# A change to a kernel

A Trainium2 kernel in raw Bass. Each change is traced through the code before it is run; then its result is given, and at the end why.

## The inputs

From the reference program:

~~~python
D_MODEL = 1024
BATCH = 1
SEQ = 1024
DEPTH = 1
D_MIX = D_MODEL
D_REC = D_MIX // 2
N_REC_BLOCKS = 8
REC_BLOCK = D_REC // N_REC_BLOCKS
CONV_WIDTH = 4
RGLRU_C = 8.0
D_ATT = D_MIX - D_REC
HEAD_DIM = 64
N_HEADS = D_ATT // HEAD_DIM
Q_BLOCK = 128
D_IN_PROJ = 2 * D_REC + 3 * D_ATT + N_HEADS
N_EXPERTS = 32
TOP_K = 4
D_EXPERT = D_MODEL
SWIGLU_LIMIT = 7.0
SWIGLU_ALPHA = 1.702
EXPERT_BLOCK = 128
EPS = 1e-6
kernel_name = "hybrid_rglru_fox_moe_layer"
_drawn_inputs = setup_inputs
def setup_inputs(seed: int = 0) -> dict:
    key = jax.random.key(seed)
    ks = jax.random.split(key, 24)
    f32 = jnp.float32
    L = DEPTH
    def nrm(k, shape, scale):
        return jax.random.normal(k, shape, f32) * scale
    a0 = jax.random.uniform(ks[9], (L, D_REC), f32, 0.9, 0.999)
    sig = a0 ** (1.0 / RGLRU_C)
    rg_lambda = jnp.log(sig) - jnp.log1p(-sig)
    return {
        "x": nrm(ks[0], (BATCH, SEQ, D_MODEL), 1.0),
        "ln1_w": 1.0 + nrm(ks[1], (L, D_MODEL), 0.02),
        "w_in": nrm(ks[2], (L, D_MODEL, D_IN_PROJ), D_MODEL ** -0.5),
        "conv_w": nrm(ks[3], (L, CONV_WIDTH, D_REC), CONV_WIDTH ** -0.5),
        "conv_b": nrm(ks[4], (L, D_REC), 0.02),
        "w_rg_a": nrm(ks[5], (L, N_REC_BLOCKS, REC_BLOCK, REC_BLOCK), REC_BLOCK ** -0.5),
        "b_rg_a": nrm(ks[6], (L, D_REC), 0.02),
        "w_rg_i": nrm(ks[7], (L, N_REC_BLOCKS, REC_BLOCK, REC_BLOCK), REC_BLOCK ** -0.5),
        "b_rg_i": nrm(ks[8], (L, D_REC), 0.02),
        "rg_lambda": rg_lambda,
        "b_forget": jax.random.uniform(ks[10], (L, N_HEADS), f32, 1.0, 4.0),
        "q_norm_w": 1.0 + nrm(ks[11], (L, HEAD_DIM), 0.02),
        "k_norm_w": 1.0 + nrm(ks[12], (L, HEAD_DIM), 0.02),
        "rec_out_norm_w": 1.0 + nrm(ks[13], (L, D_REC), 0.02),
        "attn_out_norm_w": 1.0 + nrm(ks[14], (L, D_ATT), 0.02),
        "w_out": nrm(ks[15], (L, D_MIX, D_MODEL), D_MIX ** -0.5),
        "ln2_w": 1.0 + nrm(ks[16], (L, D_MODEL), 0.02),
        "w_router": nrm(ks[17], (L, D_MODEL, N_EXPERTS), D_MODEL ** -0.5),
        "b_router": nrm(ks[18], (L, N_EXPERTS), 0.01),
        "w_gate_up": nrm(ks[19], (L, N_EXPERTS, D_MODEL, 2 * D_EXPERT), D_MODEL ** -0.5),
        "b_gate_up": nrm(ks[20], (L, N_EXPERTS, 2 * D_EXPERT), 0.02),
        "w_down": nrm(ks[21], (L, N_EXPERTS, D_EXPERT, D_MODEL), D_EXPERT ** -0.5),
        "b_down": nrm(ks[22], (L, N_EXPERTS, D_MODEL), 0.02),
    }
def setup_inputs(seed=0):
    import zlib
    import numpy as np
    out = dict(_drawn_inputs(seed))
    spreads = {}
    factors = {'b_rg_a': 4.714,
     'b_rg_i': 4.983,
     'q_norm_w': 2.759,
     'k_norm_w': 2.759,
     'b_gate_up': 6.825,
     'b_down': 7.832}
    for name, (base, spread) in spreads.items():
        noise = np.random.default_rng([zlib.crc32(name.encode()), seed]).standard_normal(out[name].shape)
        drawn = base * np.exp(spread * noise) if base else spread * noise
        out[name] = __import__('jax').numpy.asarray(drawn.astype(out[name].dtype))
    for name, factor in factors.items():
        out[name] = (out[name] * factor).astype(out[name].dtype)
    return out
~~~

## The kernel

This version passes the check below. Parts that the changes do not touch are left out, as marked.

~~~python
from contextlib import ExitStack
import concourse.bass as bass
from concourse import mybir
P = 128
D = 1024
S = 1024
T = S // P
KT = D // P
DR = 512
CT = DR // P
H, HD = 8, 64
TAPS = 4
E_, TOPK = 32, 4
CHUNK = 256
NB = CHUNK // P
# ... lines 16 to 20 left out
ITEMS = E_ + TOPK * S // CHUNK
# ... lines 22 to 27 left out
AX = mybir.AxisListType
# ... lines 29 to 33 left out
        self.eng, self.sem, self.n = eng, sem, 0
# ... lines 35 to 38 left out
def stage_a(nc, m, a):
    with ExitStack() as ctx:
        def at(name, shape, dt, off):
            return nc.alloc_sbuf_tensor_at("A_" + name, shape, dt, offset=m.base + off)
        def sem(name):
            m.done_sems.append(nc.alloc_semaphore(name="A_" + name))
            return m.done_sems[-1]
        def psum(name, shape):
            return ctx.enter_context(nc.psum_tensor("A_" + name, shape, F32))
# ... lines 48 to 52 left out
        w_hi = [at(f"w_hi{i}", [P, KT, P], F32R, o + 4 * KIB * (3 + i)) for i in range(2)]
# ... lines 54 to 131 left out
        block = ctx.enter_context(nc.Block())
# ... lines 133 to 192 left out
        def _(act):
            step = Chain(act, act_step)
            def split_hi(n):
                act.wait_ge(w_in_s[n % 3], 16 * (n // 3 + 1))
                if n < 16:
                    if n >= 2:
                        act.wait_ge(proj_s, n - 1)
                    act.activation(w_hi[n % 2][:], w_st[n % 3][:], ACT.Copy).then_inc(whi_s, 1)
# ... lines 201 to 234 left out
            def recur(c):
# ... lines 236 to 240 left out
                for b in range(2):
                    r, o_ = slice(b * HD, (b + 1) * HD), (b + 1) % 2 * HD
# ... lines 243 to 323 left out
        def _(dve):
            step = Chain(dve, dve_step)
            def split_lo(n):
                dve.wait_ge(whi_s, n + 1)
                hi = w_hi[n % 2][:] if n < 16 else v_hi[:, :, (n - 16) * P:(n - 15) * P]
                lo = w_lo[n % 2][:] if n < 16 else v_lo[:, :, (n - 16) * P:(n - 15) * P]
                dve.tensor_tensor(lo, w_st[n % 3][:], f32(hi), ALU.subtract).then_inc(wlo_s, 1)
# ... lines 331 to 352 left out
            def h_part(g):
                half, k = g // KT, g % KT
                dve.wait_ge(h_hi_s, g + 1)
                dve.scalar_tensor_tensor(out=h_lo[:, k, half * 512:(half + 1) * 512], in0=p_g[g % 2][:, g // 2 % 2, :],
                                         scalar=ln1[:, k:k + 1], in1=f32(h_hi[:, k, half * 512:(half + 1) * 512]),
                                         op0=ALU.mult, op1=ALU.subtract).then_inc(h_lo_s, 1)
# ... lines 359 to 408 left out
            for n in range(16):
# ... lines 410 to 435 left out
                elif n == 10:
                    log1p_exp(T * H, 2)
                    dve.tensor_tensor(m.logf[:], z, zlog, ALU.subtract).then_inc(logf_s, 1)
# ... lines 439 to 466 left out
            dve.tensor_tensor(rs[:], rs[:], rs_b[0:NR, :], ALU.subtract).then_inc(rest_s, 1)
            dve.wait_ge(mid_s, 1)
            dve.tensor_tensor(rs_b[64:64 + NR, :], rs[:], rs_b[32:32 + NR, :], ALU.subtract).then_inc(rest_s, 1)
            dve.wait_ge(c_hi_s, 1)
            dve.tensor_tensor(c_row[:], c_row[:], m.c_b[0:H, :], ALU.subtract).then_inc(c_rest, 1)
            dve.wait_ge(c_mid_s, 1)
            step(dve.tensor_tensor(m.c_b[64:64 + H, :], c_row[:], m.c_b[32:32 + H, :], ALU.subtract))
# ... lines 474 to 476 left out
        def _(pe):
            def three(out, hi, lo, xhi, xlo, first, last):
                pe.matmul(out, hi, xhi, start=first, stop=False)
                pe.matmul(out, hi, xlo, start=False, stop=False)
                return pe.matmul(out, lo, xhi, start=False, stop=last)
# ... lines 482 to 495 left out
            def project(n, half, k):
                r = slice(half * 512, (half + 1) * 512)
                return three(p_in[n % 2][:, half, :], w_hi[n % 2][:, k, :], w_lo[n % 2][:, k, :],
# ... lines 499 to 535 left out
            def gates(c):
# ... lines 537 to 542 left out
                for half in range(2):
                    for g, w in enumerate((wa, wi)):
                        for b in range(2):
                            r, o_ = slice(b * HD, (b + 1) * HD), (b + g) % 2 * HD
# ... lines 547 to 574 left out
            for n in range(2, 16):
                project_all(n)
                if n <= 8 and n % 2 == 0:
                    gates(n // 2 - 1)
# ... lines 579 to 591 left out
            for t in range(T):
                if t >= 4:
                    pe.wait_ge(v_act, t - 3)
                for k in range(KT):
                    r = slice(t * P, (t + 1) * P)
# ... lines 597 to 604 left out
def stage_b(nc, m, a):
    with ExitStack() as ctx:
        def at(name, shape, dt, off):
            return nc.alloc_sbuf_tensor_at("B_" + name, shape, dt, offset=m.base + off)
        def sem(name):
            return ctx.enter_context(nc.semaphore("B_" + name))
# ... lines 611 to 620 left out
        p_s = [ctx.enter_context(nc.psum_tensor(f"B_p_s{i}", [P, S], F32)) for i in range(2)]
        p_t = ctx.enter_context(nc.psum_tensor("B_p_t", [P, S], F32))
        p_o = [ctx.enter_context(nc.psum_tensor(f"B_p_o{i}", [P, DR], F32)) for i in range(2)]
# ... lines 624 to 644 left out
        def rows_of(q, side):
            i = blocks[q][side]
            return slice(i * P, (i + 1) * P)
        def out_at(side):
            return 2 * P * side
        def home_of(n):
            return p_o[1] if n % 4 >= 2 else p_t
# ... lines 652 to 655 left out
        def spread_home(h):
            if h < 2:
                return [p_s[h][:, 0:512], p_s[h][:, 512:S]]
            return [p_t[:, 0:512], p_t[:, 512:S]] if h % 2 == 0 else [p_o[0][:], p_o[1][:]]
        block = ctx.enter_context(nc.Block())
# ... lines 661 to 669 left out
        def _(pe):
# ... lines 671 to 680 left out
            def score_pair(n):
# ... lines 682 to 688 left out
                for c0 in range(0, L, 512):
                    c1 = min(c0 + 512, L)
                    for e in range(2):
                        r = slice(e * HD, (e + 1) * HD)
# ... lines 693 to 828 left out
        def _(dve):
# ... lines 830 to 835 left out
            def subtract(n):
# ... lines 837 to 846 left out
                dve.tensor_tensor_reduce(out=tile_of(n)[:, 0:L], in0=p_s[n % 2][:, 0:L], in1=c_key[:, h, 0:L],
                                         scale=1.0, scalar=-3.0e38, op0=ALU.subtract, op1=ALU.max,
# ... lines 849 to 876 left out
            subtract(0)
            subtract(1)
            key_rows(4)
            subtract(2)
            subtract(3)
# ... lines 882 to 884 left out
            for u in range(NU):
                n = 4 * u
                inverse(n + 2)
                if u + 1 < NU:
                    subtract(n + 4)
                    subtract(n + 5)
# ... lines 891 to 893 left out
                if u + 1 < NU:
                    subtract(n + 6)
                    subtract(n + 7)
# ... lines 897 to 902 left out
                if u % 2 and u // 2 < KT - 2:
                    k = u // 2
                    dve.wait_ge(wo_hi_s, k + 1)
                    dve.tensor_tensor(m.wo_lo[:, k, :], wo_raw[:, k, :], f32(m.wo_hi[:, k, :]),
                                      ALU.subtract).then_inc(wo_lo_s, 1)
# ... lines 908 to 911 left out
def stage_c(nc, m, a):
    with ExitStack() as ctx:
        def at(name, shape, dt, off):
            return nc.alloc_sbuf_tensor_at("C_" + name, shape, dt, offset=m.base + off)
        def sem(name):
            return ctx.enter_context(nc.semaphore("C_" + name))
# ... lines 918 to 931 left out
        p_m = [ctx.enter_context(nc.psum_tensor(f"C_p_m{i}", [P, 512], F32)) for i in range(2)]
        p_o = [ctx.enter_context(nc.psum_tensor(f"C_p_o{i}", [P, D], F32)) for i in range(2)]
        p_l = [ctx.enter_context(nc.psum_tensor(f"C_p_l{i}", [P, E_], F32)) for i in range(2)]
# ... lines 935 to 943 left out
        block = ctx.enter_context(nc.Block())
# ... lines 945 to 969 left out
        def _(pool):
            step = Chain(pool, pool_step)
            pool.wait_ge(mix_lo_s, CT)
            for ap, pattern, base, mult in ((m.iota_e, [[1, E_]], 0, 0), (m.iota_lo, [[1, P], [0, GROUP]], 0, 0),
                                            (m.iota_hi, [[1, NB * (ITEMS + 1)], [0, GROUP]], 0, 0),
                                            (m.row_no, [[P, T], [0, TOPK]], 1, 1),
                                            (m.spare, [[0, ITEMS + 1], [P, NB]], S, 1), (m.item_no, [[0, 1]], 0, 1),
                                            (m.limit, [[-FINE, NV + 1]], WIDTHS[1] + FINE, 0),
                                            (m.fulls, [[CHUNK, S // CHUNK]], CHUNK, 0)):
# ... lines 979 to 984 left out
            step(pool.memset(m.limit[:, 0:1], float(CHUNK)))
# ... lines 986 to 990 left out
        def _(act):
# ... lines 992 to 1000 left out
            for g in range(2 * CT):
                c, half = g % CT, g // CT
                r = slice(half * 512, (half + 1) * 512)
# ... lines 1004 to 1022 left out
        def _(dve):
            step = Chain(dve, dve_step)
            for c in range(CT):
                dve.wait_ge(mix_hi_s, c + 1)
                dve.tensor_tensor(mix_lo[:, c, :], m.rec[:, c, :], f32(mix_hi[:, c, :]), ALU.subtract).then_inc(mix_lo_s, 1)
            for half in range(2):
                r = slice(half * 512, (half + 1) * 512)
# ... lines 1030 to 1033 left out
                if half == 0:
                    for i in range(2):
                        k = KT - 2 + i
                        dve.wait_ge(wo_hi_s, i + 1)
                        dve.tensor_tensor(m.wo_lo[:, k, :], wo_raw[:, k, :], f32(m.wo_hi[:, k, :]),
                                          ALU.subtract).then_inc(wo_lo_s, 1)
                for c in range(CT):
                    dve.wait_ge(mix_hi_s, CT + 4 * half + c + 1)
                    dve.tensor_tensor(mix_lo[:, CT + c, r], m.att[:, c, r], f32(mix_hi[:, CT + c, r]),
                                      ALU.subtract).then_inc(mix_lo_s, 1)
            dve.wait_ge(in_s, 48)
            def logits(t):
# ... lines 1046 to 1048 left out
                q = slice(TOPK * t, TOPK * (t + 1))
# ... lines 1050 to 1054 left out
                step(dve.tensor_reduce(m.chosen_b[:, t, :], m.picked[:, q, :].rearrange("p k e -> p e k"), AX.X, ALU.max))
# ... lines 1056 to 1075 left out
        def _(pe):
            def part(t, ks):
                r = slice(t * P, (t + 1) * P)
                for half in range(2):
                    w = slice(half * 512, (half + 1) * 512)
# ... lines 1081 to 1141 left out
def stage_d(nc, m, a):
    NI = ITEMS + 1
    SLOTB = NB * NI
# ... lines 1145 to 1149 left out
    with ExitStack() as ctx:
# ... lines 1151 to 1163 left out
        def sem(name):
            return ctx.enter_context(nc.semaphore("D_" + name))
        ex, esum = at("ex", [P, T, TOPK], F32), at("esum", [P, T], F32)
        cnt, full, rem = (at(n, [P, E_], F32) for n in ("cnt", "full", "rem"))
        four = at("four", [P, S // CHUNK, E_], F32)
# ... lines 1169 to 1186 left out
        p_pos = ctx.enter_context(nc.psum_tensor("D_p_pos", [P, T, E_], F32))
        p_cnt = ctx.enter_context(nc.psum_tensor("D_p_cnt", [P, E_], F32))
        p_row = ctx.enter_context(nc.psum_tensor("D_p_row", [P, SLOTB], F32))
        p_gate = ctx.enter_context(nc.psum_tensor("D_p_gate", [P, 2, SLOTB], F32))
        p_b = ctx.enter_context(nc.psum_tensor("D_p_b", [P, 32, E_], F32))
        p_eid = ctx.enter_context(nc.psum_tensor("D_p_eid", [P, P], F32))
        p_warm = ctx.enter_context(nc.psum_tensor("D_p_warm", [P, 4 * P], F32))
# ... lines 1194 to 1196 left out
        bias_in, bias_mm, bias_s = sem("bias_in"), sem("bias_mm"), sem("bias_s")
        eid_s, eid_mm, items_s = sem("eid_s"), sem("eid_mm"), sem("items_s")
        rows_in_s, zeroed, idx_s = sem("rows_in_s"), sem("zeroed"), sem("idx_s")
        block = ctx.enter_context(nc.Block())
        @block.sync
        def _(sp):
# ... lines 1203 to 1205 left out
            e = sp.value_load(m.items[0:1, 0:1], min_val=0, max_val=E_ - 1)
# ... lines 1207 to 1209 left out
        def _(pool):
# ... lines 1211 to 1214 left out
            pool.tensor_copy(m.first_idx[:], m.rows_in[:, 0:NB]).then_inc(idx_s, 1)
            pool.wait_ge(idx_s, 1)
            for b in range(NB):
                pool.indirect_dma_start(m.first_rows[:, b, :], None, m.h2_d,
                                        bass.IndirectOffsetOnAxis(ap=m.first_idx[:, b:b + 1], axis=0),
                                        bounds_check=token_max, oob_is_err=False).then_inc(m.gathered, 16)
        @block.scalar
        def _(act):
# ... lines 1223 to 1225 left out
            act.activation(m.bias[:], p_b[:, 0:24, :].rearrange("p j e -> p e j"), ACT.Copy).then_inc(bias_s, 1)
        @block.vector
        def _(dve):
            step = Chain(dve, dve_step)
            dve.tensor_tensor(ex[:], m.top8[:, :, 0:TOPK], m.top8[:, :, 0:1].to_broadcast([P, T, TOPK]),
                              ALU.subtract).then_inc(gap_s, 1)
            dve.wait_ge(pos_mm, 1)
            step(dve.tensor_copy(cnt[:], p_cnt[:]))
            step(dve.tensor_tensor(four[:], cnt[:].unsqueeze(1).to_broadcast([P, S // CHUNK, E_]),
                                   m.fulls[:].unsqueeze(2).to_broadcast([P, S // CHUNK, E_]), ALU.is_ge))
            step(dve.tensor_reduce(full[:], four[:].rearrange("p q e -> p e q"), AX.X, ALU.add))
            step(dve.scalar_tensor_tensor(out=rem[:], in0=full[:], scalar=-float(CHUNK), in1=cnt[:],
# ... lines 1238 to 1240 left out
            step(dve.tensor_tensor(kind[:], over[:, 1:NV + 1, :], over[:, 0:NV, :], ALU.subtract))
# ... lines 1242 to 1248 left out
            step(dve.tensor_reduce(eid[:], over[:, 0:NV, :].rearrange("p v e -> p (v e)"), AX.X, ALU.add))
# ... lines 1250 to 1252 left out
            step(dve.tensor_scalar(full_rows[:], full[:], float(CHUNK), None, ALU.mult))
            step(dve.tensor_tensor(start[:], upto[:], share[:], ALU.subtract))
            step(dve.tensor_scalar(base_full[:], start[:, 0, :], float(CHUNK), None, ALU.mult))
            step(dve.tensor_tensor(start[:, 0, :], start[:, 0, :], full[:], ALU.add))
            step(dve.tensor_tensor(start[:], start[:], kind[:], ALU.mult))
            step(dve.tensor_reduce(jump[:], start[:].rearrange("p v e -> p e v"), AX.X, ALU.add))
            step(dve.scalar_tensor_tensor(out=jump[:], in0=jump[:], scalar=float(CHUNK), in1=base_full[:],
                                          op0=ALU.mult, op1=ALU.subtract))
            step(dve.tensor_tensor(jump[:], jump[:], full_rows[:], ALU.subtract))
# ... lines 1262 to 1271 left out
            step(dve.tensor_reduce(dest[:], slot_of[:], AX.X, ALU.add))
# ... lines 1273 to 1282 left out
            for g in range(0, NG, BATCH):
                at_g = slice(g, g + BATCH)
# ... lines 1285 to 1289 left out
            step(dve.tensor_reduce(esum[:], ex[:], AX.X, ALU.add))
# ... lines 1291 to 1299 left out
            step(dve.tensor_tensor(ex_lo[:], ex_q, ex_hi[:], ALU.subtract))
            for g in range(0, NG, BATCH):
                at_g = slice(g, g + BATCH)
# ... lines 1303 to 1312 left out
            step(dve.scalar_tensor_tensor(out=m.gates[:], in0=p_gate[:, 0, :], scalar=1.0 / UP, in1=low_part[:],
# ... lines 1314 to 1352 left out
def stage_e(nc, m, a, fast):
    SW, SX = (2.0 ** 8, 2.0 ** 4) if fast else (1.0, 2.0 ** 12)
    S1 = SW * SX
# ... lines 1356 to 1358 left out
    tag = "E" if fast else "G"
    NC = 12
    NG = 8
    CW = 256
    RI = 4
    RING = 6
    NP = 4
    FREE = 2
# ... lines 1367 to 1370 left out
    with ExitStack() as ctx:
        def at(name, shape, dt, off):
            return nc.alloc_sbuf_tensor_at(tag + "_" + name, shape, dt, offset=m.base + off)
        def sem(name):
            return ctx.enter_context(nc.semaphore(tag + "_" + name))
        w_st = m.w_st if fast else [at(f"w_st{i}", [P, KT, 2 * CW], F32, 16 * KIB * i) for i in range(NSLOT)]
        o = 16 * NSLOT
        if fast:
            hi_at, lo_at = [o + 4 * i for i in range(RI)] + [180, 184], [o + 4 * (RI + i) for i in range(RI)] + [194, 198]
            w_hi = [at(f"w_hi{i}", [P, KT, CW], F16, hi_at[i] * KIB) for i in range(RING)]
            w_lo = [at(f"w_lo{i}", [P, KT, CW], F16, lo_at[i] * KIB) for i in range(RING)]
        o += 8 * RI
        if fast:
            x_hi, x_lo = (at(n, [P, KT, CHUNK], F16, (o + 4 * i) * KIB) for i, n in enumerate(("x_hi", "x_lo")))
        else:
            x_f = at("x_f", [P, KT, CHUNK], F32, o * KIB)
        o += 8
        a_f = at("a_f", [P, KT, CHUNK], F32, o * KIB)
        if fast:
            a_hi, a_lo = (at(n, [P, KT, CHUNK], F16, (o + 4 * i) * KIB) for i, n in enumerate(("a_hi", "a_lo")))
        rows = at("rows", [P, NB, D], F32, 144 * KIB)
        y_t = at("y_t", [P, KT, CHUNK], F32, 152 * KIB)
        y_rows = at("y_rows", [P, NB, D], F32, 160 * KIB)
        gate, sig, up = ([at(f"{n}{i}", [P, 2, CHUNK], F32, (168 + 4 * q + 2 * i) * KIB) for i in range(2)]
                         for q, n in enumerate(("gate", "sig", "up")))
        bias = at("bias", [P, 24], F32, 202 * KIB)
        gates = at("gates", [P, NB], F32, 202 * KIB + 128)
        idx_in = at("idx_in", [P, NB], U32, 202 * KIB + 192)
        idx_out = at("idx_out", [P, NB], U32, 202 * KIB + 256)
        total, total_all, peak, peak_min = (at(n, [P, NC], F32, 203 * KIB + 64 * i)
                                            for i, n in enumerate(("total", "total_all", "peak", "peak_min")))
        warm = at("warm", [P, 1], F32, 202 * KIB + 704)
        out_of = at("out_of", [P, 4], F32, 202 * KIB + 512)
        ln2 = at("ln2", [P, KT], F32, 202 * KIB + 576)
        ln2_peak = at("ln2_peak", [P, 1], F32, 202 * KIB + 640)
        p_g, p_u, p_d, p_t = ([ctx.enter_context(nc.psum_tensor(f"{tag}_{n}{i}", [P, 2, 256], F32)) for i in range(2)]
                              for n in ("p_g", "p_u", "p_d", "p_t"))
        w_in = m.w_in if fast else [sem(f"w_in{i}") for i in range(NSLOT)]
        hi_s, lo_s, gu_mm, d_mm = sem("hi_s"), sem("lo_s"), sem("gu_mm"), sem("d_mm")
# ... lines 1410 to 1416 stand in the diff
        peak_s, fold_s, ln2_in, judge_s, bad_s, bad_mm = (sem(n) for n in (
            "peak_s", "fold_s", "ln2_in", "judge_s", "bad_s", "bad_mm"))
        x_out_s = x_lo_s if fast else x_hi_s
        down_hi_s, down_lo_s, down_peak_s, act_s, act_hi_s = (sem(n) for n in (
            "down_hi_s", "down_lo_s", "down_peak_s", "act_s", "act_hi_s"))
        def staged(c):
            return w_st[slot(c)][:, :, part(c) * CW:(part(c) + 1) * CW]
        def blocks(w):
            return -(-w // P)
        def x_step(w):
            return NP // (2 * blocks(w))
        def x_bank(g, first):
            return p_d[g - 2] if first and g >= 2 else p_t[g % 2]
        def halves(w):
            return fast and w >= HALVES
# ... lines 1432 to 1434 left out
        def border(eng, v):
            return eng.value_load(m.bounds[0:1, v:v + 1], min_val=0, max_val=ITEMS - 1)
        def early_borders(eng):
            return [border(eng, v) for v in range(EARLY)] if fast else []
        def by_class(eng, n_items, early, body):
            if not fast:
                with eng.Fori(0, n_items) as i:
                    body(i, CHUNK)
# ... lines 1443 to 1459 left out
        def expert(eng, i):
            return eng.value_load(m.items[0:1, bass.ds(i, 1)], min_val=0, max_val=E_ - 1)
        def count(eng):
            return eng.value_load((m.n_items if fast else m.n_redo)[0:1, 0:1], min_val=1 if fast else 0, max_val=ITEMS - 1)
        def if_any(eng, n_items, body):
            if fast:
                body()
            else:
                with eng.If(n_items > 0):
                    body()
        block = ctx.enter_context(nc.Block())
        @block.sync
        def _(sp):
            def load(e, q):
                sp.dma_start(w_st[q][:], weights_of(a, e, q)).then_inc(w_in[q], 16)
            if fast:
# ... lines 1476 to 1479 left out
            n_items = count(sp)
            def run():
                if fast:
# ... lines 1483 to 1502 left out
                def load_down(i, e_next):
                    sp.wait_ge(down_lo_s, NP * i + 2)
                    load(e_next, 4)
                    sp.wait_ge(down_lo_s, NP * i + 4)
                    load(e_next, 5)
                if fast:
                    n_wide = sp.value_load(m.n_wide[0:1, 0:1], min_val=0, max_val=ITEMS - 1)
# ... lines 1510 to 1516 left out
                    with sp.If(n_items - 1 > n_wide):
                        with sp.Fori(n_wide, n_items - 1) as i:
# ... lines 1519 to 1523 left out
                else:
                    with sp.Fori(0, n_items - 1) as i:
# ... lines 1526 to 1529 left out
                        sp.wait_ge(d_mm, NP * i + 2)
                        load(e_next, 4)
                        sp.wait_ge(d_mm, NP * i + 4)
                        load(e_next, 5)
                once, ahead = sp.snap(16 * n_items), sp.snap(16 * n_items + 16)
                for q in range(NSLOT):
                    sp.wait_ge(w_in[q], ahead if fast and q < 2 else once)
                sp.sem_inc(gone_s, 1)
            if_any(sp, n_items, run)
        @block.gpsimd
        def _(pool):
            def gather(i, k):
                pool.tensor_copy(idx_in[:], m.rows_in[:, bass.ds(i * NB, NB)]).then_inc(idx_s, 1)
                pool.wait_ge(idx_s, k)
                pool.sem_inc(gone_s, 1)
                for b in range(NB):
                    pool.indirect_dma_start(rows[:, b, :], None, m.h2_d, bass.IndirectOffsetOnAxis(ap=idx_in[:, b:b + 1], axis=0),
                                            bounds_check=token_max, oob_is_err=False).then_inc(gathered, 16)
            token_max = pool.to_reg(S - 1)
            def send(i):
                pool.wait_ge(y_rows_s, FREE + NP * i + 2)
                pool.sem_inc(gone_s, 1)
                for b in range(NB):
                    pool.indirect_dma_start(a.out[0], bass.IndirectOffsetOnAxis(ap=idx_out[:, b:b + 1], axis=0),
                                            y_rows[:, b, :], None, bounds_check=token_max, oob_is_err=False,
                                            compute_op=ALU.add).then_inc(scattered, 16)
            n_items = count(pool)
# ... lines 1557 to 1562 stand in the diff
                    pool.sem_inc(cleared, 1)
                    pool.sem_inc(idx_s, 1)
                    pool.sem_inc(gone_s, 1)
                else:
                    pool.memset(rows[:], 0.0).then_inc(cleared, 1)
                    pool.wait_ge(cleared, 1)
                    gather(0, 1)
                pool.iota(idx_out[:], pattern=[[P, NB]], base=S, channel_multiplier=1).then_inc(cleared, 1)
                pool.wait_ge(cleared, 2)
                pool.memset(warm[:], 0.0).then_inc(warm_s, 1)
                pool.wait_ge(warm_s, 1)
                pool.memset(gates[:], 0.0).then_inc(gates_s, 1)
                pool.wait_ge(gates_s, 1)
                pool.memset(y_t[:], 0.0).then_inc(yt_s, FREE)
                pool.wait_ge(yt_s, FREE)
                pool.memset(y_rows[:], 0.0).then_inc(y_rows_s, FREE)
                pool.wait_ge(y_rows_s, FREE)
                pool.sem_inc(gate_s, FREE)
                pool.sem_inc(up_s, FREE)
                pool.wait_ge(x_mm, NP)
                pool.wait_ge(gathered, 16 * NB)
                gather(1, 2)
                def body(i, w):
                    send(i)
                    pool.tensor_copy(gates[:], m.gates[:, bass.ds(i * NB, NB)]).then_inc(gates_s, 1)
                    pool.wait_ge(x_mm, NP * (i + 2))
                    pool.wait_ge(gathered, 16 * NB * (i + 2))
                    gather(i + 2, 2 * i + 3)
                    pool.wait_ge(scattered, 16 * NB * (i + 1))
                    pool.tensor_copy(idx_out[:], m.rows_out[:, bass.ds(i * NB, NB)]).then_inc(idx_s, 1)
                    pool.wait_ge(idx_s, 2 * i + 4)
# ... lines 1594 to 1602 stand in the diff
                act.activation(w_hi[r][:], staged(c), ACT.Copy, scale=SW).then_inc(hi_s if c < NG else down_hi_s, 1)
            def x_part(i, g, w, first=False):
                act.wait_ge(x_mm, NP * i + x_step(w) * (g + 1))
                k0, b = 4 * (g % 2), g // 2
                n = min(w - b * P, P)
                act.activation((x_hi if fast else x_f)[:, k0:k0 + 4, b * P:b * P + n],
                               x_bank(g, first)[:].rearrange("p a (b n) -> p (a b) n", n=P)[:, :, 0:n], ACT.Copy, scale=SX
                               ).then_inc(x_hi_s, x_step(w))
            def y_part(i, j, nb):
                act.wait_ge(y_mm, NP * i + (j + 2) % NP + 1)
                if j == 0:
                    act.wait_ge(scattered, 16 * NB * (i + 1))
                act.wait_ge(gates_s, i + (2 if j < 2 else 1))
                for b in range(nb):
                    ins = act.activation(y_rows[:, b, j * CW:(j + 1) * CW], p_t[j % 2][:, b, :], ACT.Copy,
                                         scale=gates[:, b:b + 1])
                ins.then_inc(y_rows_s, 1)
            any_items = None if fast else count(act)
            def run():
                if fast:
                    act.wait_ge(w_in[slot(0)], 16)
                    split_hi(0, 0)
                for g in range(NP):
                    x_part(0, g, CHUNK, True)
                if fast:
# ... lines 1628 to 1630 left out
                n_items = count(act)
                early = early_borders(act)
                def body(i, w):
                    def sigmoid(j):
                        act.wait_ge(gate_s, FREE + NP * i + j + 1)
                        act.activation(sig[j % 2][:, :, 0:w], gate[j % 2][:, :, 0:w], ACT.Sigmoid, scale=ALPHA / S1
                                       ).then_inc(sig_s, 1)
                    def y_bias(j):
                        if j == 0:
                            act.wait_ge(bias_s, i + 1)
                        act.wait_ge(d_mm, NP * i + j + 1)
                        if fast and not halves(w) and j % 2 == 1:
                            act.sem_inc(down_lo_s, 2)
# ... lines 1644 to 1648 left out
                    def activated_hi(j):
                        act.wait_ge(act_s, NP * i + j + 1)
# ... lines 1651 to 1657 left out
                    for c in range(NG):
# ... lines 1659 to 1667 left out
                        else:
                            act.wait_ge(gu_mm, NG * i + c + 1)
                            if fast:
# ... lines 1671 to 1673 left out
                        if c < 2:
                            y_part(i, 2 + c, NB)
# ... lines 1676 to 1680 left out
                    for g in range(2, 2 * blocks(w)):
                        x_part(i + 1, g, w)
                    y_bias(0)
                    if halves(w):
                        act.wait_ge(gu_mm, NG * i + NG)
                        next_hi(1)
                    y_bias(1)
                    if halves(w):
                        next_hi(2)
                    y_bias(2)
                    y_part(i, 0, blocks(w))
                    if halves(w):
                        next_hi(3)
# ... lines 1694 to 1707 stand in the diff
                    largest()
                dve.scalar_tensor_tensor(out=w_lo[r][:], in0=staged(c), scalar=SW, in1=w_hi[r][:],
                                         op0=ALU.mult, op1=ALU.subtract,
                                         accum_out=total[:, c:c + 1]).then_inc(lo_s if c < NG else down_lo_s, 1)
                if not first:
                    largest()
            def fold(k, wide):
                dve.wait_ge(fold_s, 2 * k)
                dve.wait_ge(peak_s, NG * k)
                dve.wait_ge(down_peak_s, NP * (k + 1) if wide else NP)
                dve.tensor_tensor(total_all[:], total_all[:], total[:], ALU.add).then_inc(fold_s, 1)
                dve.tensor_tensor(peak_min[:], peak_min[:], peak[:], ALU.min).then_inc(fold_s, 1)
            def x_part(i, g, w, first=False):
# ... lines 1721 to 1732 stand in the diff
                if fast:
                    dve.memset(total_all[:], 0.0).then_inc(fold_s, 1)
                    dve.memset(peak_min[:], 1.0).then_inc(fold_s, 1)
                    dve.memset(total[:, NG:NC], 0.0).then_inc(down_peak_s, 2)
                    dve.memset(peak[:, NG:NC], 1.0).then_inc(down_peak_s, 2)
                    split_lo(1, 0, 0, True)
                    for g in range(NP):
                        x_part(0, g, CHUNK, True)
                    for c in range(1, RI):
                        split_lo(c + 1, c, c, True)
                def body(i, w):
                    e = expert(dve, i)
                    dve.wait_ge(yt_s, FREE + NP * i)
# ... lines 1746 to 1748 left out
                    dve.tensor_copy(bias[:, 16:24], of_expert[:, 16:24]).then_inc(bias_s, 1)
                    def clip_gate(j):
                        if j == 0:
                            dve.wait_ge(bias_s, i + 1)
# ... lines 1753 to 1757 left out
                    def gate_times_sig(j):
                        dve.wait_ge(sig_s, NP * i + j + 1)
# ... lines 1760 to 1768 left out
                    def product(j):
                        dve.wait_ge(prod_s, NP * i + j + 1)
                        dve.wait_ge(up_s, FREE + NP * i + j + 1)
                        if j == 0:
                            dve.wait_ge(d_mm, NP * i)
# ... lines 1774 to 1777 left out
                    def activated_lo(j):
                        dve.wait_ge(act_hi_s, NP * i + j + 1)
                        dve.scalar_tensor_tensor(out=a_lo[:, 2 * j:2 * j + 2, 0:w], in0=up[j % 2][:, :, 0:w],
                                                 scalar=SA / S1 / S1, in1=a_hi[:, 2 * j:2 * j + 2, 0:w],
                                                 op0=ALU.mult, op1=ALU.subtract).then_inc(a_s, 1)
                    for c in range(NG):
# ... lines 1784 to 1789 left out
                        if halves(w):
                            cc = c + RI
                            split_lo(NG * i + cc + 1 if cc < NG else NP * i + cc - NG + 1, cc, ring(cc, w))
                            if c % 2 == 1:
                                activated_lo(j)
                        elif fast:
# ... lines 1796 to 1799 left out
                        if c % 2 == 0:
                            gate_times_sig(j)
                    if halves(w):
                        fold(i + 1, True)
                        dve.wait_ge(fold_s, 2 * (i + 2))
                    if halves(w):
                        x_part(i + 1, 0, w)
                        x_part(i + 1, 1, w)
                        split_lo(NG * (i + 1) + 1, 0, 0, True)
                        x_part(i + 1, 2, w)
                        x_part(i + 1, 3, w)
                        for c in range(1, RI):
                            split_lo(NG * (i + 1) + c + 1, c, c, True)
                    elif fast:
# ... lines 1814 to 1819 stand in the diff
                        dve.wait_ge(judge_s, k)
                    dve.wait_ge(fold_s, 2 * (n_items + 1))
                    dve.wait_ge(ln2_in, 16)
                    judge(dve.tensor_scalar(total_all[:], total_all[:], 0.0, 0.0, ALU.mult, ALU.is_equal), 1)
                    judge(dve.tensor_reduce(out_of[:, 1:2], peak_min[:], AX.X, ALU.min), 2)
                    judge(dve.tensor_reduce(ln2_peak[:], ln2[:], AX.X, ALU.max, apply_absolute_value=True), 3)
                    judge(dve.tensor_scalar(out_of[:, 2:3], ln2_peak[:], LN_HIGH, None, ALU.is_gt), 4)
                    judge(dve.tensor_scalar(out_of[:, 3:4], ln2_peak[:], LN_LOW, None, ALU.is_lt), 5)
                    judge(dve.tensor_reduce(out_of[:, 0:1], total_all[:], AX.X, ALU.add), 6)
# ... lines 1829 to 1834 stand in the diff
            if_any(dve, n_items, run)
        @block.tensor
        def _(pe):
            def turn_rows(i, g, w, free=None):
                if g == 0:
                    pe.wait_ge(gathered, 16 * NB * (i + 1))
                if free:
                    free()
                bank = x_bank(g, free is None)
                for q in range(4):
                    k = 4 * (g % 2) + q
                    ins = pe.transpose(bank[:, q // 2, (q % 2) * P:(q % 2 + 1) * P],
                                       rows[:, g // 2, k * P:(k + 1) * P], m.ident[:])
                ins.then_inc(x_mm, x_step(w))
            def turn_y(i, j, w):
                nb = blocks(w)
                if j < 2:
                    pe.wait_ge(yt_s, FREE + NP * i + j + 1)
                    pe.wait_ge(x_out_s, NP * (i + 1) + x_step(w) * (2 * nb - 1 + j))
                else:
                    pe.wait_ge(yt_s, FREE + NP * i + j - 3)
                    pe.wait_ge(y_rows_s, FREE + NP * i + j - 3)
                for b in range(nb):
                    for h in range(2):
                        ins = pe.transpose(p_t[j % 2][:, b, h * P:(h + 1) * P],
                                           y_t[:, 2 * j + h, b * P:(b + 1) * P], m.ident[:])
# ... lines 1861 to 1870 stand in the diff
                                  m.ident_b[:].unsqueeze(1).to_broadcast([P, 4, P]), start=True, stop=True)
                def body(i, w):
                    def split_chunk(c, banks, hi, lo, k0=0, k1=KT):
                        for h in range(2):
                            for k in range(k0, k1):
                                o_ = banks[:, h, 0:w]
                                wh = w_hi[ring(c, w)][:, k, h * P:(h + 1) * P]
                                wl = w_lo[ring(c, w)][:, k, h * P:(h + 1) * P]
                                pe.matmul(o_, wh, hi[:, k, 0:w], start=h == 0 and k == 0, stop=False,
                                          skip_group_check=True)
                                pe.matmul(o_, wh, lo[:, k, 0:w], start=False, stop=False, skip_group_check=True)
                                ins = pe.matmul(o_, wl, hi[:, k, 0:w], start=False, stop=k == KT - 1,
                                                skip_group_check=True)
                        if k1 == KT:
                            ins.then_inc(gu_mm if c < NG else d_mm, 1)
                    def whole_chunk(c, banks, x, k0=0, k1=KT):
                        for h in range(2):
                            for k in range(k0, k1):
# ... lines 1889 to 1892 left out
                    pe.wait_ge(x_out_s, NP * (i + 1))
                    for c in range(NG):
                        j = c // 2
                        pe.wait_ge(gate_s if c % 2 == 0 else up_s, NP * i + j + 1)
                        banks = (p_g if c % 2 == 0 else p_u)[j % 2]
                        if fast:
                            pe.wait_ge(lo_s, NG * i + c + 1)
                            split_chunk(c, banks, x_hi, x_lo)
# ... lines 1901 to 1903 left out
                        if c < 2:
                            turn_y(i, 2 + c, CHUNK)
                    for g in range(2):
                        turn_rows(i + 1, g, w, lambda: pe.wait_ge(y_rows_s, FREE + NP * i + 1 + g))
                    def down(j, k0=0, k1=KT):
                        if halves(w):
                            split_chunk(NG + j, p_d[j % 2], a_hi, a_lo, k0, k1)
                        else:
                            whole_chunk(NG + j, p_d[j % 2], a_f, k0, k1)
                    def down_lo_sy(j):
                        if halves(w):
                            pe.wait_ge(down_lo_s, NP * i + j + 1)
                        else:
                            pe.wait_ge(w_in[slot(NG + j)], 16 * (i + 1))
                        pe.wait_ge(yt_s, NP * i + j + 1)
                    down_lo_sy(0)
                    pe.wait_ge(a_s, NP * i + 3)
# ... lines 1921 to 1923 left out
                    pe.wait_ge(a_s, NP * i + 4)
                    down(0, 6, KT)
                    for g in range(2, 2 * blocks(w)):
                        turn_rows(i + 1, g, w, lambda: pe.wait_ge(x_out_s, NP * (i + 1) + g - 1))
                    down(1, 6, KT)
                    for j in range(2, NP):
# ... lines 1930 to 1932 left out
                by_class(pe, n_items, early, body)
                turn_y(n_items, 2, CHUNK)
                turn_y(n_items, 3, CHUNK)
                if fast:
# ... lines 1937 to 1941 left out
def build(nc, a, stages="ABCDEF"):
# ... lines 1943 to 1965 left out
    NI = ITEMS + 1
    o = 188 * KIB
    m.bias = at("bias", [P, E_, 24], F32, o)
    m.rows_in = at("rows_in", [P, NB * NI], U32, o + 3 * KIB)
    m.rows_out = at("rows_out", [P, NB * NI], U32, o + 3 * KIB + 512)
    m.gates = at("gates", [P, NB * NI], F32, o + 4 * KIB)
    m.items = at("items", [1, NI + 1], I32, o + 4 * KIB + 512)
    m.bounds = at("bounds", [1, NV], I32, o + 5 * KIB)
    m.n_items = m.bounds[:, NV - 1:NV]
# ... lines 1975 to 1989 left out
    m.iota_lo, m.iota_hi = table("iota_lo", [P, P, GROUP], F16), table("iota_hi", [P, NB * NI, GROUP], F16)
    m.row_no = table("row_no", [P, T * TOPK], F16)
    m.spare = table("spare", [P, NI, NB], F32)
    m.item_no, m.limit = table("item_no", [P, 1], F32), table("limit", [P, NV + 1], F32)
    m.fulls = table("fulls", [P, S // CHUNK], F32)
# ... lines 1995 to 1997 left out
    m.first_rows = at("first_rows", [P, NB, D], F32, 144 * KIB)
    m.first_idx = at("first_idx", [P, NB], U32, 202 * KIB + 192)
    o = 204 * KIB
    m.row_sum = at("row_sum", [P, T * H], F32, o + 2304)
    m.c_b = at("c_b", [3 * 32, S], BF16, 188 * KIB)
    m.sel = at("sel", [3 * 32, H], BF16, o + 2880)
    if "A" in stages:
        stage_a(nc, m, a)
        nc.clear_and_free_semaphores(m.done_sems)
        with nc.Block():
            pass
    if "B" in stages:
        stage_b(nc, m, a)
    if "C" in stages:
        stage_c(nc, m, a)
    with ExitStack() as ctx:
# ... lines 2014 to 2019 stand in the diff
            stage_e(nc, m, a, True)
            stage_e(nc, m, a, False)
    return m
_INS = ["x", "ln1_w", "w_in", "conv_w", "conv_b", "w_rg_a", "b_rg_a", "w_rg_i", "b_rg_i", "rg_lambda", "b_forget",
        "q_norm_w", "k_norm_w", "rec_out_norm_w", "attn_out_norm_w", "w_out", "ln2_w", "w_router", "b_router",
        "w_gate_up", "b_gate_up", "w_down", "b_down"]
def kernel(**inputs):
    import numpy as np
    import concourse.bacc as bacc
    from concourse.bass_utils import run_bass_kernel_spmd
    nc = bacc.Bacc("TRN2", target_bir_lowering=False, num_devices=1)
    arrays, args = {}, Memory()
    for name in _INS:
# ... lines 2033 to 2039 left out
~~~

## The check

Each version is built for the chip and then run in the instruction-level simulator with its race detector on. The run must end, and the outputs must be finite and agree with the reference within bounds. A version can fail by a data race, a semaphore race, a deadlock, NaN or inf, wrong values, a read of memory that it has not written, or a refusal by the build. The simulator fills memory that was never written with NaN and refuses most reads of bytes that still belong to an earlier tile. The race detector takes semaphore waits and drains, with what follows from them, as order. Queue order serves between TensorE's matmuls and transposes, except in the row-tile case below; on another engine it does not order a compute instruction's write after an earlier compute instruction's read, whatever the distance. It also counts as data races, when nothing orders them, two engines on one PSUM bank and 32-partition quadrant, reads included; two matmuls from different row tiles of one tiling mode into one bank and quadrant; and two Pool instructions in which different Q7 cores both read or both write the same 16 partitions, the cores being counted from each operand's start partition. A wait on an engine's compute instruction covers its earlier compute instructions. Most reads of SBUF or PSUM bytes last written under another tensor's name are refused, padding included.

## Change 1, to the kernel above

~~~diff
--- before.py
+++ after.py
@@ -1410,7 +1410,7 @@
         gate_s, up_s, yt_s, y_rows_s = sem("gate_s"), sem("up_s"), sem("yt_s"), sem("y_rows_s")
         sig_s, prod_s, a_s = sem("sig_s"), sem("prod_s"), sem("a_s")
         x_mm, x_hi_s, x_lo_s, y_mm = sem("x_mm"), sem("x_hi_s"), sem("x_lo_s"), sem("y_mm")
-        gathered, scattered = m.gathered if fast else sem("gathered"), sem("scattered")
+        gathered, scattered = (m.gathered, m.scattered) if fast else (sem("gathered"), sem("scattered"))
         bias_s, gates_s, idx_s = sem("bias_s"), sem("gates_s"), sem("idx_s")
         restored = sem("restored")
         cleared, gone_s, warm_s = sem("cleared"), sem("gone_s"), sem("warm_s")
@@ -1557,6 +1557,7 @@
             early = early_borders(pool)
             def run():
                 if not fast:
+                    pool.wait_ge(m.scattered, 16 * NB * (n_sent + 1))
                     pool.dma_start(a.out[0], m.x2_d).then_inc(restored, 16)
                     pool.wait_ge(restored, 16)
                 if fast:
@@ -1594,9 +1595,14 @@
                 by_class(pool, n_items, early, body)
                 send(n_items)
                 pool.wait_ge(gathered, 16 * NB * (n_items + 2))
-                pool.wait_ge(scattered, 16 * NB * (n_items + 1))
+                if not fast:
+                    pool.wait_ge(scattered, 16 * NB * (n_items + 1))
                 pool.sem_inc(gone_s, 1)
+            if not fast:
+                n_sent = pool.value_load(m.n_items[0:1, 0:1], min_val=1, max_val=ITEMS - 1)
             if_any(pool, n_items, run)
+            if not fast:
+                pool.wait_ge(m.scattered, 16 * NB * (n_sent + 1))
         @block.scalar
         def _(act):
             def split_hi(c, r):
@@ -1694,14 +1700,12 @@
                     y_bias(3)
                     y_part(i, 1, blocks(w))
                 by_class(act, n_items, early, body)
-                y_part(n_items, 2, NB)
-                y_part(n_items, 3, NB)
             if_any(act, any_items, run)
         @block.vector
         def _(dve):
             def split_lo(k, c, r, first=False):
                 def largest():
-                    dve.tensor_reduce(peak[:, c:c + 1], w_hi[r][:, :, 0:8], AX.XY, ALU.max,
+                    dve.tensor_reduce(peak[:, c:c + 1], w_hi[r][:, :, 0:1], AX.XY, ALU.max,
                                       apply_absolute_value=True).then_inc(peak_s if c < NG else down_peak_s, 1)
                 dve.wait_ge(hi_s if c < NG else down_hi_s, k)
                 if first:
@@ -1721,12 +1725,10 @@
                 dve.wait_ge(x_hi_s, NP * i + x_step(w) * (g + 1))
                 b = g // 2
                 n = min(w - b * P, P)
-                for h in range(2):
-                    q = 4 * (g % 2) + 2 * h
-                    r = (slice(None), slice(q, q + 2), slice(b * P, b * P + n))
-                    ins = dve.scalar_tensor_tensor(out=x_lo[r], in0=x_bank(g, first)[:, h, :].rearrange("p (b n) -> p b n", n=P)[:, :, 0:n],
-                                                   scalar=SX, in1=x_hi[r], op0=ALU.mult, op1=ALU.subtract)
-                ins.then_inc(x_lo_s, x_step(w))
+                k0 = 4 * (g % 2)
+                r = (slice(None), slice(k0, k0 + 4), slice(b * P, b * P + n))
+                dve.scalar_tensor_tensor(out=x_lo[r], in0=x_bank(g, first)[:].rearrange("p a (b n) -> p (a b) n", n=P)[:, :, 0:n],
+                                         scalar=SX, in1=x_hi[r], op0=ALU.mult, op1=ALU.subtract).then_inc(x_lo_s, x_step(w))
             n_items = count(dve)
             early = early_borders(dve)
             def run():
@@ -1814,6 +1816,16 @@
                         for g in range(2 * blocks(w)):
                             x_part(i + 1, g, w)
                 by_class(dve, n_items, early, body)
+                def last_rows(j):
+                    dve.wait_ge(y_mm, NP * n_items + j - 1)
+                    dve.wait_ge(gates_s, n_items + 1)
+                    for b in range(NB):
+                        ins = dve.tensor_scalar(y_rows[:, b, j * CW:(j + 1) * CW], p_t[j % 2][:, b, :], gates[:, b:b + 1],
+                                                None, ALU.mult)
+                    ins.then_inc(y_rows_s, 1)
+                if not fast:
+                    last_rows(2)
+                    last_rows(3)
                 if fast:
                     def judge(ins, k):
                         ins.then_inc(judge_s, 1)
@@ -1829,6 +1841,8 @@
                     judge(dve.tensor_scalar(out_of[:, 0:1], out_of[:, 0:1], NC - 0.5, None, ALU.is_lt), 7)
                     judge(dve.tensor_scalar(out_of[:, 1:2], out_of[:, 1:2], LOW, None, ALU.is_lt), 8)
                     dve.tensor_reduce(ln2_peak[:], out_of[:], AX.X, ALU.add).then_inc(bad_s, 1)
+                    last_rows(2)
+                    last_rows(3)
                     dve.wait_ge(bad_mm, 1)
                     judge(dve.tensor_scalar(ln2_peak[0:1, :], p_g[0][0:1, 0, 0:1], 0.5, None, ALU.is_gt), 9)
                     judge(dve.tensor_tensor(m.n_redo[:], ln2_peak[0:1, :], m.n_items[:], ALU.mult), 10)
@@ -1861,10 +1875,12 @@
                 ins.then_inc(y_mm, 1)
             any_items = None if fast else count(pe)
             def run():
-                for g in range(NP):
-                    turn_rows(0, g, CHUNK)
+                turn_rows(0, 0, CHUNK)
+                turn_rows(0, 1, CHUNK)
                 n_items = count(pe)
                 early = early_borders(pe)
+                turn_rows(0, 2, CHUNK)
+                turn_rows(0, 3, CHUNK)
                 if fast:
                     for _ in range(4):
                         pe.matmul(p_u[1][:].rearrange("p a n -> p (a n)"), m.ident_b[:],
@@ -2014,6 +2030,7 @@
         m.w_st = [at(f"E_w_st{q}", [P, KT, 512], F32, 16 * KIB * q) for q in range(NSLOT)]
         m.w_in = [ctx.enter_context(nc.semaphore(f"E_w_in{q}")) for q in range(NSLOT)]
         m.gathered = ctx.enter_context(nc.semaphore("E_gathered"))
+        m.scattered = ctx.enter_context(nc.semaphore("E_scattered"))
         if "D" in stages:
             stage_d(nc, m, a)
         if "E" in stages:
~~~

### Trace

**1. The diff, hunk by hunk.**
- Line 1410: in the fast stage `scattered` becomes `m.scattered`; in the redo stage it stays local.
- Line 1557: the redo stage waits on `m.scattered` before it restores `a.out[0]`.
- Line 1594: the fast stage drops its final scatter wait. The redo stage loads `n_sent` and waits at its end.
- Line 1694: ACT loses `y_part(n_items, 2/3, NB)`. `largest` now reads 1 column instead of 8.
- Line 1721: DVE's `x_part` merges two instructions into one four-chunk instruction.
- Lines 1814 and 1829: DVE gains `last_rows(2)` and `last_rows(3)`, touching `p_t[0]`, `p_t[1]`, `y_rows`, `gates` and `y_rows_s`.
- Line 1861: PE issues row transposes 2 and 3 after `count` and `early_borders`.
- Line 2014: `m.scattered` is allocated.

**2. Does the scatter count still match?** Fast sends are `send(0)` to `send(n-1)` in the bodies plus `send(n_items)`, which is n+1 sends of NB DMAs at 16 each. The new target is `16 * NB * (n_sent + 1)`, with `n_sent` taken from `m.n_items`, the same number as the fast `count`. For n=1 and NB=2, both sides give 64. The semaphore is allocated in the outer context, so it outlives stage E. `n_sent` is assigned before `if_any` calls `run`, so the closure finds it. The counts agree.

**3. Can the redo stage overwrite `y_rows` or `idx_out` while the last fast scatter reads them?** Both lie at the same addresses in both stages (160 KiB, and 202 KiB + 256). In the redo stage Pool writes them first, after `pool.wait_ge(m.scattered, ...)`. Later writers of `y_rows` wait on `gates_s`, which Pool raises after that wait. The DRAM restore is behind it too. If there is no redo, the wait after `if_any` holds the end. This closes at the added wait in `run`.

**4. The merged `x_part`.** For w=256 the input `"p a (b n) -> p (a b) n"` with a=2, b=2 gives [P, 4, 128], and the output is [P, 4, 128] from k0. The ACT version already used this view on the same banks. PSUM is one input and SBUF the other, so only one tensor input is from PSUM. The increment `x_step(w)` is unchanged. It is legal.

**5. `largest` and the PE order.** The reduction over [P, 8, 1] still writes one value per partition, of columns that are written. It narrows a guard; a false alarm would lead to the redo path, not to wrong values. On PE, `turn_rows(0,2)` and `(0,3)` keep order after 0 and 1, and use `p_d` by `x_bank`. Neither `count` nor `early_borders` waits on those transposes in the printed lines.

**6. `last_rows` waits against the removed `y_part`.** The old `y_part(n,2)` waited for y_mm `4n + (2+2)%4 + 1` = 4n+1, and j=3 for 4n+2. The new one waits for `NP*n + j - 1` = 4n+1 and 4n+2. `gates_s` is n+1 in both. The `tensor_scalar` takes PSUM in, SBUF out, and a [P,1] scalar, which is legal. The data waits match.

**7. Could DVE write columns 512 to 1023 while `send(n-1)` still reads them?** DVE waits for `turn_y(n,2)`. That waits for `y_rows_s >= FREE + 4n - 1`. Per item ACT increments in the order `y_part(i,2)`, `(i,3)`, `(i,0)`, `(i,1)`. So FREE+4n-1 is reached at `y_part(n-1,0)`, which waited for `scattered >= 16*NB*n`. That covers sends 0 to n-1, and the order carries through.

**8. Who can now satisfy each wait on `y_rows_s`?** Before, Pool's memset gave FREE and afterwards only ACT incremented, in queue order. Now DVE increments too. Take n=1, FREE=2, NP=4.
- ACT, body 0: `y_part(0,2)` gives 3, `(0,3)` gives 4, `(0,0)` gives 5, `(0,1)` gives 6.
- PE tail: `turn_y(1,2)` waits for `FREE + 4 + 2 - 3` = 5 and raises y_mm to 5.
- PE tail: `turn_y(1,3)` waits for `FREE + 4 + 0` = 6, and then writes `p_t[1]`.
- DVE: `last_rows(2)` waits for y_mm 5 and `gates_s` 2, then adds 1 to `y_rows_s`.

After 5, two increments can supply the sixth: ACT's `y_part(0,1)`, the intended one, or DVE's `last_rows(2)`.

**9. Does anything order DVE's increment after ACT's `y_part(n-1,1)`?** ACT runs `y_part(i,0)`, then possibly `next_hi(3)`, `y_bias(3)`, `y_part(i,1)`. The y_mm value 4n+1 comes from `turn_y(n,2)`, whose other wait, `yt_s >= FREE + 4n - 1`, asks for the third y part only. PE's previous `turn_y(n-1,1)` merely precedes `y_part(n-1,1)`. `gates_s` n+1 comes from Pool's body n-1, right after `send(n-1)`. `y_part(n-1,1)` signals only `y_rows_s`, and it is ACT's last instruction in the loop. The only waits that need that increment are `turn_y(n,3)` and `send(n)`, neither of which precedes `last_rows(2)`.

In the fast stage the judge chain stands first, but it waits on `fold_s`, `ln2_in` and `judge_s`; none comes from that ACT instruction. DVE being usually late is timing, not order.

**10. The consequence.** If DVE supplies the count first, `turn_y(n,3)` transposes into `p_t[1]` while `y_part(n-1,1)` still reads it, unless the `yt_s` wait happens to cover it. That wait, FREE+4n, covers `y_bias(3)`, which precedes `y_part(n-1,1)` in ACT's queue, so it does not. The same unordered pair is therefore also a bank conflict on an unlucky schedule. `send(n)` waits for FREE+4n+2, which needs every increment, so it is unaffected.

**11. Weighing.** Scatter hand-over, x split and PE reorder close. The open fault is `y_rows_s`, incremented by ACT and DVE with no order between `y_part(n-1,1)` and `last_rows(2)`, while PE waits for the count in between. The ambiguity exists on every schedule in the fast stage, whereas the overlap on `p_t[1]` needs a late ACT. The forecast is a semaphore race, with a data race on `p_t[1]` as the second possibility.

Verdict before the run: it fails with a semaphore race (chance of passing: 8 in 100).

### Result

The version failed with a semaphore race.

~~~text
SemaphoreRace: PE (I-19529) waits for semaphore $185 E_y_rows_s >= 130, which can be met by Activation (I-8865) (incremented it to 130) and also by DVE (I-11468) (incremented it to 131): on hardware the wait may pass after either.
~~~

## Trying a fix

Step 9 found it. At n_items = 32, PE's `turn_y(n_items, 3, CHUNK)` waits for 130; Activation's `y_part(31, 1)` raises `E_y_rows_s` to 130, DVE's `last_rows(2)` to 131. DVE must await Activation's count; a wait inside `last_rows` serves both stages.

~~~diff
--- before.py
+++ after.py
@@ -1820,4 +1820,5 @@
                     dve.wait_ge(y_mm, NP * n_items + j - 1)
                     dve.wait_ge(gates_s, n_items + 1)
+                    dve.wait_ge(y_rows_s, FREE + NP * n_items + j - 2)
                     for b in range(NB):
                         ins = dve.tensor_scalar(y_rows[:, b, j * CW:(j + 1) * CW], p_t[j % 2][:, b, :], gates[:, b:b + 1],
~~~

For 32 items DVE first waits for 130, which Pool and Activation alone can supply, so its increments to 131 and 132 follow every increment that PE counted. At j = 3 the target 131 is met by DVE's own first part. `y_part(31, 1)` needs nothing from `last_rows`, so no cycle arises. The remaining risk is another fault hidden behind this one, around the late scatter or in left-out lines; it weighs less than the closed order. Chance of passing: 85 in 100.

The patched version passed the check.

The run confirms that no other fault was hidden in what it exercised; it was a simulator run, not one on a chip. The patch cures the fault: "dve.wait_ge(y_rows_s, FREE + NP * n_items + j - 2)" keeps DVE's increments behind those that PE counts. It gives up the overlap of `last_rows(2)` with ACT's last `y_part`. At j = 3 the wait only makes DVE await its own first part, which the count does not need, so one wait before `last_rows(2)` would do. That `y_part` "needs nothing" from `last_rows` rests partly on left-out lines of `y_bias`.

## Why change 1 failed

The race detector's rule is this: for a wait for at least a count, an increment that the wait did not count is safe when it is ordered after the wait, or after the increments that the wait counted. DVE's first increment was ordered after neither.

In the earlier kernel both tail `y_part` calls were on ACT, whose queue kept the increments in sequence.

A run on a chip could go wrong (not tried): passing early, PE writes `p_t[1]` while ACT reads it, and the PSUM page of the Trainium skill says colliding reads raise an error and mostly return wrong data.

The trace in hindsight. The forecast was right. Step 8 decided it by counting who can supply the sixth increment for n = 1; step 9 confirmed that no printed wait orders `y_part(n-1,1)` before `last_rows(2)`.

Step 10's claim about `yt_s` rests on left-out lines, since the end of `y_bias`, where it would raise `yt_s`, is not printed. The overlap on `p_t[1]` that it names is closed in the patched version: there the count that `turn_y(n,3)` needs can be completed by ACT alone. The first result also settles whether the judge chain orders the two increments: it does not.

To carry over, when an instruction that increments a counted semaphore moves to another engine, check each wait for at least a count on that semaphore: an increment that the wait does not count is safe when it is ordered after the wait, or after the increments that it counts; otherwise add a wait that gives this order, or give the new engine its own semaphore.
